# A change to a kernel

A Trainium2 kernel in raw Bass. Each change is traced through the code before it is run; then its result is given, and at the end why.

## The inputs

From the reference program:

~~~python
D_MODEL = 1024
BATCH = 1
SEQ = 256
DEPTH = 2
A_HEAD_DIM = 64
A_HEADS = D_MODEL // A_HEAD_DIM
DILATED_PAIRS = ((128, 1), (512, 4), (2048, 16))
DBLK = 128
MLA_HEADS = D_MODEL // 64
Q_RANK = 3 * D_MODEL // 8
KV_RANK = D_MODEL // 4
NOPE_DIM = 64
ROPE_DIM = 32
QK_DIM = NOPE_DIM + ROPE_DIM
V_DIM = 64
QBLK = 128
ROPE_THETA = 10000.0
N_EXPERTS = 64
N_GROUPS = 8
TOPK_GROUPS = 4
TOP_K = 6
EXPERT_DIM = D_MODEL // 4
SHARED_DIM = D_MODEL // 4
ROUTED_SCALE = 2.5
EXPERT_BLOCK = 256
NORM_EPS = 1e-6
kernel_name = 'yoco_dilated_mla_moe_adaln_block'
_drawn_inputs = setup_inputs
def setup_inputs(seed: int = 0) -> dict:
    key = jax.random.key(seed)
    ks = jax.random.split(key, 40)
    ctr = [0]
    def nxt():
        ctr[0] += 1
        return ks[ctr[0] - 1]
    f32 = jnp.float32
    D = D_MODEL
    n_a, n_b = _layer_split()
    def w(shape, fan_in, scale=1.0):
        return jax.random.normal(nxt(), shape, f32) * (scale * fan_in ** -0.5)
    def gain(shape):
        return 1.0 + 0.05 * jax.random.normal(nxt(), shape, f32)
    def small(shape, s):
        return s * jax.random.normal(nxt(), shape, f32)
    x = jax.random.normal(nxt(), (BATCH, SEQ, D), f32)
    c = jax.random.normal(nxt(), (BATCH, D), f32)
    pos = (jnp.arange(SEQ, dtype=jnp.int32)[None, :]
           + jax.random.randint(nxt(), (BATCH, 1), 0, 64, dtype=jnp.int32))
    return {
        'x': x, 'c': c, 'pos': pos,
        'ada_w': w((DEPTH, D, 6 * D), D, 0.5),
        'ada_b': small((DEPTH, 6 * D), 0.05),
        'norm1_g': gain((DEPTH, D)),
        'norm2_g': gain((DEPTH, D)),
        'a_w_qkv': w((n_a, D, 3 * A_HEADS * A_HEAD_DIM), D),
        'a_q_norm': gain((n_a, A_HEAD_DIM)),
        'a_k_norm': gain((n_a, A_HEAD_DIM)),
        'a_w_o': w((n_a, A_HEADS * A_HEAD_DIM, D), A_HEADS * A_HEAD_DIM),
        'kv_ada_w': w((D, 2 * D), D, 0.5),
        'kv_ada_b': small((2 * D,), 0.05),
        'kv_norm_g': gain((D,)),
        'kv_w_down': w((D, KV_RANK + ROPE_DIM), D),
        'kv_latent_norm': gain((KV_RANK,)),
        'kv_w_uk': w((KV_RANK, MLA_HEADS * NOPE_DIM), KV_RANK),
        'kv_w_uv': w((KV_RANK, MLA_HEADS * V_DIM), KV_RANK),
        'kv_k_norm': gain((QK_DIM,)),
        'b_w_dq': w((n_b, D, Q_RANK), D),
        'b_q_latent_norm': gain((n_b, Q_RANK)),
        'b_w_uq': w((n_b, Q_RANK, MLA_HEADS * QK_DIM), Q_RANK),
        'b_q_norm': gain((n_b, QK_DIM)),
        'b_w_o': w((n_b, MLA_HEADS * V_DIM, D), MLA_HEADS * V_DIM),
        'moe_w_router': w((DEPTH, D, N_EXPERTS), D),
        'moe_router_bias': small((DEPTH, N_EXPERTS), 0.01),
        'moe_w_gate_up': w((DEPTH, N_EXPERTS, D, 2 * EXPERT_DIM), D),
        'moe_w_down': w((DEPTH, N_EXPERTS, EXPERT_DIM, D), EXPERT_DIM),
        'moe_shared_gate_up': w((DEPTH, D, 2 * SHARED_DIM), D),
        'moe_shared_down': w((DEPTH, SHARED_DIM, D), SHARED_DIM),
    }
def setup_inputs(seed=0):
    import zlib
    import numpy as np
    out = dict(_drawn_inputs(seed))
    spreads = {}
    factors = {'kv_norm_g': 4.284,
     'kv_latent_norm': 3.358,
     'kv_k_norm': 5.584,
     'b_q_latent_norm': 4.97,
     'b_q_norm': 7.57}
    for name, (base, spread) in spreads.items():
        noise = np.random.default_rng([zlib.crc32(name.encode()), seed]).standard_normal(out[name].shape)
        drawn = base * np.exp(spread * noise) if base else spread * noise
        out[name] = __import__('jax').numpy.asarray(drawn.astype(out[name].dtype))
    for name, factor in factors.items():
        out[name] = (out[name] * factor).astype(out[name].dtype)
    return out
~~~

## The kernel

This version passes the check below. Parts that the changes do not touch are left out, as marked.

~~~python
import itertools
from contextlib import ExitStack
import numpy as np
import concourse.bass as bass
from concourse import mybir
P = 128
F32 = mybir.dt.float32
F32R = mybir.dt.float32r
I32 = mybir.dt.int32
ALU = mybir.AluOpType
ACT = mybir.ActivationFunctionType
AX_X = mybir.AxisListType.X
# ... lines 13 to 15 left out
KT = D // P
# ... lines 17 to 32 left out
ADA = 4 * 512
FIXED = 4
# ... lines 35 to 52 left out
def plan_passes():
# ... lines 54 to 56 left out
    for kind in "qqpqpqpqpxqpqpqpqpqp":
        if kind == "q":
            add_pass(*[(next(narrow), 32) for _ in range(4)])
        elif kind == "p":
            add_pass(*[(next(wide), 64) for _ in range(2)])
# ... lines 62 to 70 left out
def slots_in_turn(p):
    first = positions(p + 1)[0]
    turn = [4] + [(first + i) % 4 for i in range(4)]
    return [j % 4 if j < first else turn[(j - first) % 5] for j in range(E)]
# ... lines 75 to 79 left out
for _name, _n in (("ident", P), ("ones", P), ("quarters", 4), ("strips", 1), ("eps", 1), ("halfpi", 1),
# ... lines 81 to 94 left out
def constants():
# ... lines 96 to 102 left out
    put("ones", 1.0)
# ... lines 104 to 108 left out
    first = lambda e: E - 1 - e + 32768 * np.maximum(FIXED - e, 0)
    put("bonus_row", first(np.arange(E))[None, :])
    put("bonus_col", np.where(q < E, first(q), 0))
# ... lines 112 to 120 left out
def build(nc: bass.Bass, t: dict, out: bass.AP):
    with ExitStack() as ctx:
        sems = {}
        def sem(name):
            if name not in sems:
                sems[name] = ctx.enter_context(nc.semaphore(name))
            return sems[name]
        def sb(name, shape, dt=F32, scope=ctx):
            return scope.enter_context(nc.sbuf_tensor(name, shape, dt))
        bank = [ctx.enter_context(nc.psum_tensor(f"bank{i}", [P, 512], F32)) for i in range(8)]
# ... lines 131 to 146 left out
        csilu = sb("csilu", [P, KT])
# ... lines 148 to 151 left out
        small = sb("small", [P, 64])
        eps_c = cst[:, CO["eps"][0]:CO["eps"][1]]
        def const(name, rows=P):
            return cst[0:rows, CO[name][0]:CO[name][1]]
# ... lines 156 to 160 left out
        with ExitStack() as att:
# ... lines 162 to 172 left out
            with ExitStack() as first:
                qkn = sb("qkn", [P, 4, NT * N], scope=first)
                sq = sb("sq", [P, 2, NT * N], scope=first)
                ssq = sb("ssq", [P, 8, 8], scope=first)
                srt = sb("srt", [P, 8, 8], scope=first)
                srs = sb("srs", [P, 8, 8], scope=first)
            with ExitStack() as heads:
# ... lines 180 to 182 left out
                acc = sb("acc", [P, ADA], scope=heads)
# ... lines 184 to 266 left out
                    loads_b.append((rows_b[r:r + 1, rep * n:rep * n + n], src))
            return loads_a, loads_b
        ROWS_A, ROWS_B = rows_loads()
        chunks = []
        def chunk(name, src, k, n):
            chunks.append((name, src, k, n))
        def by_rows(w):
            return w.rearrange("(k p) n -> p k n", p=P)
        def ada_chunks(g, k0, k1):
            for k in range(k0, k1):
                src, j = (t["ada_w"][g // 3], g % 3) if g < 6 else (t["kv_ada_w"], 0)
                chunk(("ada", g, k), src.rearrange("(p k) n -> p k n", k=KT)[:, k:k + 1, j * ADA:(j + 1) * ADA], 1, ADA)
# ... lines 279 to 286 stand in the diff
            ada_chunks(g, 0, KT)
        for l in range(2):
            if l == 1:
                ada_chunks(4, 0, KT)
                kvd = by_rows(t["kv_w_down"])
                chunk(("kvd", 1, 0), kvd[:, :, 0:KVR], KT, KVR)
                chunk(("kvd", 1, 1), kvd[:, :, KVR:KVR + ROPE], KT, ROPE)
                dq = by_rows(t["b_w_dq"][0])
                chunk(("dq", 1, 0), dq[:, :, 0:256], KT, 256)
                chunk(("dq", 1, 1), dq[:, :, 256:QR], KT, QR - 256)
                chunk(("uk", 1, 0), by_rows(t["kv_w_uk"]), 2, D)
# ... lines 298 to 300 left out
            wo = by_rows(t["a_w_o"][0] if l == 0 else t["b_w_o"][0])
            for j in range(4):
                ada_chunks(ADA_IN_WO[l], 2 * j, 2 * j + 2)
                chunk(("wo", l, j), wo[:, :, j * 256:(j + 1) * 256], KT, 256)
# ... lines 305 to 307 left out
        number = {c[0]: i for i, c in enumerate(chunks)}
# ... lines 309 to 311 left out
        for l in range(2):
            a = ring_of(number[("sgu", l, 0)])
# ... lines 314 to 321 left out
        def slot(name):
            i = number[name]
# ... lines 324 to 346 left out
        def _(sp):
            def load_chunks(names):
                for name in names:
                    i = number[name]
                    _, src, k, n = chunks[i]
                    if i >= RING:
                        sp.wait_ge(sem("chunk_used"), i - RING + 1)
# ... lines 354 to 360 left out
            def gu_load(l, j, e, half):
# ... lines 362 to 364 left out
                elif GU_SLOT[j] == 4:
                    sp.wait_ge(sem("chunk_used"), number[("sgu", l, 1)] + 1)
# ... lines 367 to 392 left out
            cut = [number[("sgu", 0, 1)] + 1, len(order)]
            done = 0
            for l in range(2):
                if l == 0:
# ... lines 397 to 426 left out
                    done = number[("ada", 3, 0)]
                    load_chunks(order[9:done])
                    sp.wait_ge(sem("qkv_ps"), 12)
                else:
# ... lines 431 to 433 left out
                    load_chunks(order[done:number[("uq", 1, 0)]])
                    done = number[("uq", 1, 0)]
# ... lines 436 to 448 left out
                sp.wait_ge(sem("ada_sums"), SUMS_TURN[ADA_IN_WO[l]])
                pass_loads(l, 1)
                sp.wait_ge(sem("order"), l + 1)
                for p in range(2, NP):
                    pass_loads(l, p)
                    if p == SHARED_DOWN:
                        sp.wait_ge(sem("chunk_used"), number[("sgu", l, 1)] + 1)
# ... lines 456 to 468 left out
                if l == 0:
                    ahead = order[done:done + RING]
                    load_chunks([c for c in ahead if ring_of(number[c]) not in xg_rings])
                    sp.wait_ge(sem("routed"), 1)
                    load_chunks([c for c in ahead if ring_of(number[c]) in xg_rings])
# ... lines 474 to 478 left out
        def _(pe):
            def use(name):
                i = number[name]
                pe.wait_ge(sem(f"chunk_in{ring_of(i)}"), 16 * (i // RING + 1))
                return slot(name)
            def used(ins):
                ins.then_inc(sem("chunk_used"), 1)
            def mm(o, a, b, first, last):
                return nc.tensor.matmul(o, a, b, start=first, stop=last)
            def tr(o, a, rows=P):
                return nc.tensor.transpose(o, a, const("ident")[0:rows, 0:rows])
            def norm_transposes(n):
# ... lines 491 to 493 left out
                        for ti in range(NT):
                            k = 2 * j + kk
                            last = tr(bank[j][:, kk * N + ti * P:kk * N + (ti + 1) * P], xn[:, ti, k * P:(k + 1) * P])
                    last.then_inc(sem("xT_ps"), 1)
                if n == 3:
                    gate_half(3, 0)
                    gate_half(3, 1, 6)
                pe.wait_ge(sem("hT_dve"), 2 * n + 4)
                pe.wait_ge(sem("hT_act"), 2 * n)
            def ada_columns(g):
                pe.wait_ge(sem("row_sb"), ADA_TURN[g] + 1)
# ... lines 505 to 532 stand in the diff
            def attention(l, q_of, k_of):
                heads, pairs = H * l, H // 2 * l
                def scores(g):
                    if g >= 2:
                        pe.wait_ge(sem("s_ready"), heads + 2 * g - 2)
                    for c0, c1, kn in ((0, P, P), (P, SC, N)):
                        for h in (2 * g, 2 * g + 1):
                            last = mm(bank[h % 4][:, c0:c1], q_of(h)[:, c0:c0 + P], k_of(h)[:, 0:kn], True, True)
                    last.then_inc(sem("s_ps"), 1)
                def p_transposes(h):
                    pe.wait_ge(sem("p_norm"), heads + h + 1)
                    if h >= 2:
                        pe.wait_ge(sem("pT_sb"), heads + h - 1)
                    for c in range(3):
                        last = tr(bank[4 + h % 2][:, c * P:(c + 1) * P], p_sb[:, h % 4, c * P:(c + 1) * P])
                    last.then_inc(sem("pT_ps"), 1)
                def values(g):
                    pe.wait_ge(sem("pT_sb"), heads + 2 * g + 2)
                    if g >= 1:
                        pe.wait_ge(sem("o_sb"), pairs + g)
                    for q, c, ti in ((0, 0, 0), (1, 1, 0), (1, 2, 1)):
                        for u, h in enumerate((2 * g, 2 * g + 1)):
                            last = mm(bank[6][u * HD:(u + 1) * HD, q * P:(q + 1) * P], v_sb[:, ti, h * HD:(h + 1) * HD],
                                      pT_sb[:, h % 4, c * P:(c + 1) * P], c < 2, c != 1)
                    last.then_inc(sem("o_ps"), 1)
# ... lines 558 to 572 stand in the diff
                    if g >= 3:
                        values(g - 3)
                pe.wait_ge(sem("o_sb"), pairs + H // 2)
# ... lines 576 to 584 stand in the diff
                ada_sums(ADA_IN_WO[l])
                ada_columns(ADA_IN_WO[l])
            def experts(l):
                pe.wait_ge(sem("router_in"), 16 * 5)
                for ti in range(NT):
                    for k in range(KT):
                        last = mm(bank[4][:, ti * E:(ti + 1) * E], hT[:, k, ti * P:(ti + 1) * P], w_router[:, l, k, :],
                                  k == 0, k == KT - 1)
                last.then_inc(sem("logits"), 1)
                for j in range(4):
                    ti, half = j // 2, j % 2
                    for k in range(4):
                        last = tr(bank[j][:, k * P:(k + 1) * P], hT[:, 4 * half + k, ti * P:(ti + 1) * P])
                    last.then_inc(sem("h_ps"), 1)
                def shared_gate_up(j, f, b):
                    w = use(("sgu", l, j))
                    for k in range(KT):
                        last = mm(bank[b][:, f * N:(f + 1) * N], w[:, k, f * P:(f + 1) * P], hT[:, k, :], k == 0, k == KT - 1)
                    if f == FE // P - 1:
                        used(last)
                pe.wait_ge(sem("gate_sb"), 6 * l + 2)
# ... lines 606 to 608 left out
                mm(bank[4][:, 0:E], const("tri"), chosen[:, 0, :], True, True)
                mm(bank[4][:, E:2 * E], const("ones"), chosen[:, 0, :], True, False)
                mm(bank[4][:, E:2 * E], const("tri"), chosen[:, 1, :], False, True).then_inc(sem("ranks"), 1)
                for ti in range(NT):
                    mm(bank[5][0:E, 0:E], const("ones")[:, 0:E], chosen[:, ti, :], ti == 0, ti == NT - 1)
                for ti in range(NT):
                    last = mm(bank[5][0:E, E:E + 1], chosen[:, ti, :], const("ones")[:, 0:1], ti == 0, ti == NT - 1)
                last.then_inc(sem("counts"), 1)
                shared_gate_up(0, 1, 6)
                def gather_half(i, half, banks=(4, 7)):
                    pe.wait_ge(sem(f"sel_ready{l}"), i + 1)
                    for kk in range(4):
                        o = bank[banks[kk // 2]][:, (kk % 2) * N:(kk % 2 + 1) * N]
                        for ti in range(NT):
                            for h in (h_hi, h_lo):
                                last = mm(o, h[:, ti, 4 * half + kk, :], sel[:, ti, :], ti == 0 and h is h_hi,
                                          ti == NT - 1 and h is h_lo)
                    last.then_inc(sem(f"gath_done{l}"), 1)
                def gather_pair(p):
                    pe.wait_ge(sem(f"sel_ready{l}"), p - (NP - NP // 2 - 1))
                    for k in range(KT):
                        o = bank[4 if k < 4 else 7][:, (k % 4) * P:(k % 4 + 1) * P]
                        for ti in range(NT):
                            for h in (h_hi, h_lo):
                                last = mm(o, h[:, ti, k, :], sel[:, ti, 0:P], ti == 0 and h is h_hi, ti == NT - 1 and h is h_lo)
                    last.then_inc(sem(f"gath_done{l}"), 1)
                def gate_up(p):
# ... lines 636 to 640 left out
                    for half in range(2):
                        for j in positions(p):
                            pe.wait_ge(sem(f"gu_in{GU_SLOT[j]}{half}"), 16 * loads(GU_SLOT, l, j))
                        for k in range(half * KT // 2, (half + 1) * KT // 2):
                            for c0, w, j, _ in PASSES[p]:
                                c = P * (p % 2) + c0
                                last = mm(bank[GU_BANK[p]][c0:c0 + w, :], xg[l][p // 2 % 2][:, k, c:c + w],
                                          gu_slot[l][GU_SLOT[j]][:, k, :], k == 0, k == KT - 1)
                        last.then_inc(sem(f"gu_done{l}"), 1)
                def scatter(count, first=False, stop=False):
                    pe.wait_ge(sem(f"y_act{l}"), 2 * count)
                    pe.wait_ge(sem(f"y_dve{l}"), count)
                    for ti in range(NT):
                        for half in range(2):
                            for y in (y_hi, y_lo):
                                last = nc.tensor.matmul(bank[2 * ti + half][:, :], st[:, ti * P:(ti + 1) * P],
                                                        y[:, half * 512:(half + 1) * 512], start=first and y is y_hi,
# ... lines 658 to 669 left out
                def down(p):
# ... lines 671 to 673 left out
                    for half in range(2):
                        if half == 1 and p < NP - 2:
                            pe.wait_ge(sem(f"xg_ready{l}"), p + 3)
                        for f in range(2):
                            for c0, w, j, _ in PASSES[p]:
                                last = mm(bank[6 + half][c0:c0 + w, :], hhT[:, f, c0:c0 + w],
# ... lines 680 to 703 left out
                mm(bank[5][0:1, 128:128 + E], const("row")[0:E, :], hot[:, :], True, True).then_inc(sem("order_ps"), 1)
                mm(bank[1][0:E, 128:131], const("tri")[0:E, 0:E], flag[:, 0:3], True, False)
                mm(bank[1][0:E, 129:131], const("ones")[0:E, 0:E], flag[:, 0:2], False, False)
                mm(bank[1][0:E, 130:131], const("ones")[0:E, 0:E], flag[:, 0:1], False, True)
                mm(bank[1][0:1, 132:133], flag[:, 3:4], const("ones")[0:E, 0:1], True, True).then_inc(sem("places"), 1)
                pe.wait_ge(sem("tabT"), l + 1)
                for r in range(2):
                    for ti in range(NT):
                        last = mm(bank[0][:, (2 * r + ti) * E:(2 * r + ti + 1) * E], rtT[:, r, ti * P:(ti + 1) * P], hot[:, :],
# ... lines 713 to 717 left out
                for ti in range(NT):
                    o = bank[1][:, 256 + ti * OVER:256 + (ti + 1) * OVER]
                    mm(o, rtT[:, 0, ti * P:(ti + 1) * P], onehot[:, 4, :], True, False)
                    mm(o, const("ones")[0:E, :], onehot[:, 3, :], False, True)
                for ti in range(NT):
                    mm(bank[1][:, 384 + ti * OVER:384 + (ti + 1) * OVER], rtT[:, 1, ti * P:(ti + 1) * P], onehot[:, 4, :],
                       True, True)
                mm(bank[1][0:1, 192:192 + OVER], const("row")[0:E, :], onehot[:, 4, :], True, True).then_inc(sem("over_ps"), 1)
# ... lines 726 to 729 left out
                for p in range(1, NP):
# ... lines 731 to 739 left out
                    scatter(p, first=p == 1)
# ... lines 741 to 750 left out
                with pe.If(trips > NP):
                    with pe.Fori(NP, trips) as p:
# ... lines 753 to 757 left out
                        for k in range(KT):
                            for u in range(2):
                                last = mm(bank[5][u * C:(u + 1) * C, :], xg[l][0][:, k, u * C:(u + 1) * C],
# ... lines 761 to 765 left out
                        for half in range(2):
                            for f in range(2):
                                for u in range(2):
                                    last = mm(bank[6 + half][u * C:(u + 1) * C, :], hhT[:, f, u * C:(u + 1) * C],
# ... lines 770 to 780 left out
            def block_sums(j):
                if j:
                    pe.wait_ge(sem("mod_sb"), j)
                for s in range(2):
                    pe.wait_ge(sem(f"ada_0_in{j}{s}"), 16)
                    for k in range(2):
                        for q in range(4):
                            last = nc.tensor.matmul(bank[7][32 * q:32 * q + 1, s * N:(s + 1) * N], csilu[:, 2 * q + k:2 * q + k + 1],
# ... lines 789 to 791 left out
            def block_columns(j):
                pe.wait_ge(sem("row_sb"), j + 1)
                for m in range(4):
                    last = mm(bank[7][:, m:m + 1], ada_row[:, m * P:(m + 1) * P], const("strips"), True, True)
# ... lines 796 to 809 left out
            pe.wait_ge(sem("const_in"), 16)
            pe.wait_ge(sem("rows_in"), 16 * len(ROWS_A))
            tr(bank[0][:, 0:P], rows_a[:, :]).then_inc(sem("vcol_ps"), 1)
            pe.wait_ge(sem("csilu"), 1)
# ... lines 814 to 830 left out
            nc.tensor.transpose(bank[5][:, 0:NROWS_B], rows_b[0:NROWS_B, :], const("ident")[0:NROWS_B, 0:NROWS_B])\
# ... lines 832 to 838 left out
                        last = tr(bank[4 + c % 2][:, b2 * N + ti * P:b2 * N + (ti + 1) * P],
                                  qkn[:, c % 4, ti * N + b2 * P:ti * N + (b2 + 1) * P])
                last.then_inc(sem("qkT_ps"), 1)
            for c in range(4, 12):
                if c % 2 == 0:
                    pe.wait_ge(sem(f"qkv_in{c // 2}"), 16)
                w = qkv_w[c // 2 % 3][:, :, c % 2 * 256:c % 2 * 256 + 256]
                if c >= 5:
                    pe.wait_ge(sem("qkv_sb"), c - 4)
                for ti in range(NT):
                    for k in range(KT):
# ... lines 850 to 865 stand in the diff
            pair = lambda tt: (lambda h: tt[HD * (h % 2):HD * (h % 2) + HD, h // 2, :])
            attention(0, pair(qT), pair(kT))
            norm_transposes(1)
            experts(0)
            ada_steps(4, 0, KT)
            norm_transposes(2)
            ada_columns(4)
            for i, (name, b, n) in enumerate(((("kvd", 1, 0), 4, KVR), (("kvd", 1, 1), 5, ROPE), (("dq", 1, 0), 6, 256),
                                              (("dq", 1, 1), 7, QR - 256))):
                w = use(name)
                if b == 7:
                    pe.wait_ge(sem("mod_sb"), ADA_TURN[4] + 1)
                src = hkvT if name[0] == "kvd" else hT
                for ti in range(NT):
                    for k in range(KT):
                        last = mm(bank[b][:, ti * n:(ti + 1) * n], src[:, k, ti * P:(ti + 1) * P], w[:, k, :],
# ... lines 882 to 888 left out
            def up(name, src, kn, n, banks):
                w = use(name)
                for ti in range(NT):
                    for half, b in enumerate(banks[ti]):
                        for k in range(kn):
                            last = mm(bank[b][:, 0:n], src[:, k, ti * P:(ti + 1) * P], w[:, k, half * n:(half + 1) * n],
# ... lines 895 to 935 left out
        def _(act):
            A = ["act", 0, act]
            def after(name):
                act.wait_ge(sem("chunk_used"), number[name] + 1)
# ... lines 940 to 946 left out
            act.wait_ge(sem("c_in"), 16)
            nc.scalar.activation(csilu[:, :], c_col[:, :], ACT.Silu).then_inc(sem("csilu"), 1)
            def norm_root(n):
                if n == 0:
                    act.wait_ge(sem("x_in"), 16)
                    act.wait_ge(sem("const_in"), 16)
                else:
                    act.wait_ge(sem("x_new"), n)
                squares = junk[:, :] if n else hT[:, 0:D // N, :].rearrange("p k n -> p (k n)")
                for ti in range(NT):
                    link(A, nc.scalar.activation(squares, x[:, ti, :], ACT.Square, accum_out=small[:, ti:ti + 1]))
# ... lines 958 to 963 stand in the diff
                if g in (4, 6):
                    after(("ada", g, KT - 1))
                copy(row_of[g][:, :], bank[7][:, :]).then_inc(sem("row_sb"), 1)
            def norm(n, outs):
                norm_root(n)
                if n == 2:
                    ada_rows(4)
                act.wait_ge(sem("amp"), AMP_TURN[n])
                for j in (1, 3):
                    act.wait_ge(sem("xT_ps"), 4 * n + j + 1)
                    for a, s0, dst in outs:
                        for kk in range(2):
                            k = 2 * j + kk
                            last = nc.scalar.activation(dst[:, k, :], bank[j][:, kk * N:(kk + 1) * N], ACT.Identity,
                                                        bias=mod[:, s0 + k:s0 + k + 1], scale=amp[:, a, k:k + 1])
                    last.then_inc(sem("hT_act"), 1)
# ... lines 980 to 986 stand in the diff
                            act.wait_ge(sem("s_ready"), heads + h + 1)
                            if h >= 4:
                                act.wait_ge(sem("pT_ps"), heads + h - 3)
                            for ti, (c0, c1) in enumerate(((0, P), (P, SC))):
                                last = nc.scalar.activation(p_sb[:, h % 4, c0:c1], s_sb[:, h % 4, c0:c1], ACT.Exp,
                                                            bias=nmax[:, h, ti:ti + 1], accum_out=lsum[:, h, ti:ti + 1])
                            last.then_inc(sem("p_ready"), 1)
                    if 2 <= g < H // 2 + 2:
                        if g >= 4:
                            act.wait_ge(sem("o_ps"), pairs + g - 3)
                        for h in (2 * g - 4, 2 * g - 3):
                            act.wait_ge(sem("pT_ps"), heads + h + 1)
                            copy(pT_sb[:, h % 4, :], bank[4 + h % 2][:, 0:SC]).then_inc(sem("pT_sb"), 1)
# ... lines 1000 to 1005 stand in the diff
                nc.scalar.activation(score[:, :, :].rearrange("p t e -> p (t e)"), bank[4][:, 0:NT * E], ACT.Sigmoid)\
                    .then_inc(sem("score"), 1)
                for j in range(4):
                    act.wait_ge(sem("h_ps"), 4 * l + j + 1)
                    copy(interleaved(h_hi, j), in_order(bank[j])).then_inc(sem("h_act"), 1)
                def gathered(i, half, banks=(4, 7)):
                    act.wait_ge(sem(f"gath_done{l}"), 2 * i + half + 1)
                    for b in (1, 0):
                        k = 4 * half + 2 * b
                        last = copy(xg[l][i % 2][:, k:k + 2, :].rearrange("p k c -> p (k c)"), bank[banks[b]][:, :])
                    last.then_inc(sem(f"xg_ready{l}"), 1)
# ... lines 1017 to 1038 left out
                    y_high(p)
                act.wait_ge(sem("table"), l + 1)
                trips = act.value_load(tab_i[0:1, ITEMS:ITEMS + 1], min_val=NP, max_val=NP + OVER // 2)
                with act.If(trips > NP):
                    with act.Fori(NP, trips) as p:
                        act.wait_ge(sem(f"gath_done{l}"), p + 1)
                        for b, k in ((7, 4), (4, 0)):
                            last = copy(xg[l][0][:, k:k + 4, 0:P], bank[b][:, :].rearrange("p (k c) -> p k c", c=P))
                        last.then_inc(sem(f"xg_ready{l}"), 1)
                        silu(p, 5)
                        y_high(p)
            for j in range(4):
# ... lines 1051 to 1058 stand in the diff
                        act.wait_ge(sem("ssq"), c - 1)
                    nc.scalar.activation(sq[:, c % 2, :], bank[QKV_BANK[c % 5]][:, :], ACT.Square).then_inc(sem("sq"), 1)
                    act.wait_ge(sem("ssq"), c + 1)
                    nc.scalar.activation(srt[:, c, :], ssq[:, c, :], ACT.Sqrt, bias=eps_c, scale=1.0 / HD)\
                        .then_inc(sem("srt"), 1)
                if c >= 4:
                    b = c - 4
                    act.wait_ge(sem("qkT_ps"), b + 1)
                    src = bank[4 + b % 2][:, :]
                    if b < 4:
                        copy(qT[:, 2 * b:2 * b + 2, :].rearrange("p k n -> p (k n)"), src, scale=qk_gain[:, 0:1])\
# ... lines 1070 to 1075 stand in the diff
            act.wait_ge(sem("angles"), 1)
            for a in range(2):
                last = nc.scalar.activation(ang[:, 4 + a, :, :], ang[:, 2 + a, :, :], ACT.Sin)
            last.then_inc(sem("sines"), 1)
            norm(2, ((2, 48, hT), (4, 96, hkvT)))
            act.wait_ge(sem("lat_raw"), 1)
            for ti in range(NT):
                nc.scalar.activation(junk[:, 512 + ti * ROPE:512 + (ti + 1) * ROPE], kpe[:, ti, :], ACT.Square, accum_out=small[:, 12 + ti:13 + ti])
                link(A, nc.scalar.activation(junk[:, 0:KVR], lat_kv[:, ti, :], ACT.Square, accum_out=small[:, 8 + ti:9 + ti]))
            nc.scalar.activation(small[:, 14:16], small[:, 8:10], ACT.Sqrt, bias=eps_c, scale=1.0 / KVR)\
                .then_inc(sem("lat_rt"), 1)
            act.wait_ge(sem("lat_raw"), 2)
            for ti in range(NT):
                link(A, nc.scalar.activation(junk[:, 0:QR], lat_q[:, ti, :], ACT.Square, accum_out=small[:, 10 + ti:11 + ti]))
            nc.scalar.activation(small[:, 16:18], small[:, 10:12], ACT.Sqrt, bias=eps_c, scale=1.0 / QR)\
# ... lines 1091 to 1109 left out
            def qk_root(n):
                act.wait_ge(sem("qk_ss"), n + 1)
                r = slice(0, 32) if n == 0 else slice(8 * n - 8, 8 * n)
                nc.scalar.activation(hs_row(3 if n == 0 else 2)[:, r], hs_row(1 if n == 0 else 0)[:, r], ACT.Sqrt, bias=eps_c,
# ... lines 1114 to 1128 left out
            for g in range(8):
                act.wait_ge(sem("mT_ps"), 2 * g + 1)
                copy(qT[0:QK, 2 * g:2 * g + 2, :].rearrange("p k n -> p (k n)"), bank[g % 2][0:QK, :], scale=qk_gain[0:QK, 1:2])\
                    .then_inc(sem("mT_act"), 1)
            attention(1)
            norm(3, ((3, 72, hT),))
            experts(1)
        @block.vector
        def _(dve):
            V = ["dve", 0, dve]
            v = nc.vector
            def after(name):
# ... lines 1141 to 1146 stand in the diff
                dve.wait_ge(sem("ada_ps"), ADA_TURN[g] + 1)
                v.tensor_tensor(mod[:, 16 * g:16 * g + 16], bank[7][:, 0:16], bias, ALU.add).then_inc(sem("mod_sb"), 1)
                dve.wait_ge(sem("mod_sb"), ADA_TURN[g] + 1)
                if a is not None:
                    v.scalar_tensor_tensor(out=amp[:, a, :], in0=mod[:, s0:s0 + 8], scalar=1.0, in1=gain, op0=ALU.add,
                                           op1=ALU.mult).then_inc(sem("amp"), 1)
            def gate_half(n, half, b=7):
                dve.wait_ge(sem("gate_in"), 32 * (n // 2 + 1))
                dve.wait_ge(sem("gate_ps"), 2 * n + half + 1)
                gh = gate[:, n % 2, half * 512:(half + 1) * 512]
                v.tensor_tensor(gh, bank[b][:, :], gh, ALU.add).then_inc(sem("gate_sb"), 1)
            def ada_step(g, k):
                i = number[("ada", g, k)]
                if k == 0 and g != 1:
                    dve.wait_ge(sem("ada_sums"), SUMS_TURN[g] - 1)
                dve.wait_ge(sem(f"chunk_in{ring_of(i)}"), 16 * (i // RING + 1))
                w = slot(("ada", g, k))[:, 0, :]
                if k == 0:
                    ins = v.tensor_scalar(acc[:, :], w, csilu[:, 0:1], None, ALU.mult)
                else:
                    ins = v.scalar_tensor_tensor(out=acc[:, :], in0=w, scalar=csilu[:, k:k + 1], in1=acc[:, :], op0=ALU.mult,
                                                 op1=ALU.add)
                ins.then_inc(sem("chunk_used"), 1)
                dve.wait_ge(sem("chunk_used"), i + 1)
            def norm_scale(n):
                dve.wait_ge(sem("x_rt"), n + 1)
                link(V, v.reciprocal(small[:, 4:6], small[:, 2:4]))
                for ti in range(NT):
                    v.tensor_scalar(xn[:, ti, :], x[:, ti, :], small[:, 4 + ti:5 + ti], None, ALU.mult)\
# ... lines 1176 to 1179 left out
                    modulation(3, 2, 56, col("norm1_g", 8, 8))
                if n == 3:
                    modulation(5, 3, 80, col("norm2_g", 8, 8))
                dve.wait_ge(sem("amp"), AMP_TURN[n])
                for j in (0, 2):
                    dve.wait_ge(sem("xT_ps"), 4 * n + j + 1)
                    for a, s0, dst in outs:
                        for kk in range(2):
                            k = 2 * j + kk
                            last = v.tensor_scalar(dst[:, k, :], bank[j][:, kk * N:(kk + 1) * N], amp[:, a, k:k + 1],
                                                   mod[:, s0 + k:s0 + k + 1], ALU.mult, ALU.add)
                    last.then_inc(sem("hT_dve"), 1)
# ... lines 1192 to 1202 stand in the diff
                        dve.wait_ge(sem("s_ps"), pairs + g + 1)
                        if g >= 2:
                            dve.wait_ge(sem("p_ready"), heads + 2 * g - 2)
                        if l == 0:
                            for h in both:
                                slope = float(np.exp2(np.float32(-8.0 * (h + 1) / H)))
                                last = v.scalar_tensor_tensor(out=s_sb[:, h % 4, :], in0=negrel[:, :], scalar=slope,
                                                              in1=bank[h % 4][:, 0:SC], op0=ALU.mult, op1=ALU.add)
                            link(V, last)
                        for h in both:
                            src, mask = (s_sb[:, h % 4, :], const("logcount")) if l == 0 else (bank[h % 4], const("causal"))
                            for ti, (c0, c1) in enumerate(((0, P), (P, SC))):
# ... lines 1215 to 1229 left out
                dve.wait_ge(sem("gate_sb"), 4 * l + 2)
                for c in range(4):
                    for k in (2 * c, 2 * c + 1):
                        ada_step(ADA_IN_WO[l], k)
                    after(("wo", l, c))
# ... lines 1235 to 1241 left out
            def experts(l):
# ... lines 1243 to 1293 left out
                def slots_from_1(n, w):
                    return const("slot1")[:, 0:w].unsqueeze(1).unsqueeze(1).broadcast_to([P, NT, n, w])
# ... lines 1296 to 1309 left out
                v.scalar_tensor_tensor(out=keys[:, 0, :], in0=bank[5][0:E, 0:E], scalar=float(E), in1=const("bonus_row", E),
                                       op0=ALU.mult, op1=ALU.add)
                v.tensor_copy(count[:, 0:1], bank[5][0:E, E:E + 1])
                link(V, v.scalar_tensor_tensor(out=count[:, 1:2], in0=bank[5][0:E, E:E + 1], scalar=float(E),
                                               in1=const("bonus_col", E), op0=ALU.mult, op1=ALU.add))
                link(V, v.tensor_scalar(keys[:, 1, :], keys[:, 0, :], count[:, 1:2], None, ALU.is_gt))
                link(V, v.tensor_reduce(rank[:, 0:1], keys[:, 1, :], AX_X, ALU.add))
                v.tensor_scalar(hot[:, :], const("rank_of", E), rank[:, 0:1], None, ALU.is_equal)
# ... lines 1318 to 1338 left out
                for c in range(3):
                    last = v.tensor_scalar(onehot[:, c, :], const("iota", E), place[:, c:c + 1], flag[:, c:c + 1],
# ... lines 1341 to 1410 left out
                dve.wait_ge(sem("gate_sb"), 4 * l + 4)
# ... lines 1412 to 1434 left out
                    k = 2 * j + kk
                    last = v.tensor_scalar(hT[:, k, :], bank[XT_BANK[j]][:, kk * N:(kk + 1) * N], amp[:, 0, k:k + 1], mod[:, k:k + 1],
                                           ALU.mult, ALU.add)
                last.then_inc(sem("hT_dve"), 1)
            dve.wait_ge(sem("vcol_ps"), 2)
            link(V, v.tensor_copy(vcol[:, P:NROWS], bank[5][:, 0:NROWS_B]))
            link(V, v.memset(qk_gain[:, 1:2], QK ** -0.5))
            link(V, v.tensor_tensor(qk_gain[:, 0:1], col("a_q_norm"), col("a_k_norm"), ALU.mult))
            link(V, v.tensor_scalar(qk_gain[:, 0:1], qk_gain[:, 0:1], HD ** -0.5, None, ALU.mult))
            link(V, v.scalar_tensor_tensor(out=qk_gain[0:HD, 1:2], in0=col("b_q_norm", rows=HD), scalar=QK ** -0.5,
                                           in1=col("kv_k_norm", rows=HD), op0=ALU.mult, op1=ALU.mult))
# ... lines 1446 to 1460 stand in the diff
                    link(V, v.tensor_copy(pos_qf[:, :], pos_q[:, :]))
                    v.tensor_scalar(negrel[:, 0:P], pos_kf[:, 0:P], pos_qf[:, 0:1], None, ALU.subtract)
                    link(V, v.tensor_scalar(negrel[:, P:SC], pos_kf[:, :], pos_qf[:, 1:2], None, ALU.subtract))
                if c < 8:
# ... lines 1465 to 1471 stand in the diff
                        dve.wait_ge(sem("qkT_ps"), c - 3)
                    v.tensor_tensor(qkn[:, c % 4, :].rearrange("p (g d) -> p g d", d=HD),
                                    bank[QKV_BANK[c % 5]][:, :].rearrange("p (g d) -> p g d", d=HD),
                                    srs[:, c, :].unsqueeze(2).broadcast_to([P, 8, HD]), ALU.mult).then_inc(sem("qkv_sb"), 1)
                else:
                    dve.wait_ge(sem("qkv_ps"), c + 1)
                    v.tensor_copy(v_sb[:, :, (c - 8) * N:(c - 7) * N], bank[QKV_BANK[c % 5]][:, :].rearrange("p (t n) -> p t n", t=NT))\
                        .then_inc(sem("qkv_sb"), 1)
                for g, k in turns:
                    ada_step(g, k)
            attention(0)
            norm(1, ((1, 24, hT),))
            experts(0)
            for ti in range(NT):
                link(V, v.tensor_scalar(ang[:, 0, ti, :], const("inv"), pos_qf[:, ti:ti + 1], None, ALU.mult))
# ... lines 1487 to 1505 left out
            for n, (lat, s0) in enumerate(((lat_kv, 14), (lat_q, 16))):
                dve.wait_ge(sem("lat_rt"), n + 1)
                link(V, v.reciprocal(small[:, s0 + 4:s0 + 6], small[:, s0:s0 + 2]))
                for ti in range(NT):
                    last = v.tensor_scalar(lat[:, ti, :], lat[:, ti, :], small[:, s0 + 4 + ti:s0 + 5 + ti], None, ALU.mult)
# ... lines 1511 to 1533 left out
            v.tensor_tensor(hs_rs[:, 1, :, :], hs_rs[:, 1, :, :], small[:, 12:14].unsqueeze(2).broadcast_to([P, NT, H]), ALU.add)\
# ... lines 1535 to 1576 left out
            gate_half(3, 0)
            gate_half(3, 1, 6)
# ... lines 1579 to 1599 left out
~~~

## The check

Each version is built for the chip and then run in the instruction-level simulator with its race detector on. The run must end, and the outputs must be finite and agree with the reference within bounds. A version can fail by a data race, a semaphore race, a deadlock, NaN or inf, wrong values, a read of memory that it has not written, or a refusal by the build. The simulator fills memory that was never written with NaN and refuses most reads of bytes that still belong to an earlier tile. The race detector takes semaphore waits and drains, with what follows from them, as order. Queue order serves between TensorE's matmuls and transposes, except in the row-tile case below; on another engine it does not order a compute instruction's write after an earlier compute instruction's read, whatever the distance. It also counts as data races, when nothing orders them, two engines on one PSUM bank and 32-partition quadrant, reads included; two matmuls from different row tiles of one tiling mode into one bank and quadrant; and two Pool instructions in which different Q7 cores both read or both write the same 16 partitions, the cores being counted from each operand's start partition. A wait on an engine's compute instruction covers its earlier compute instructions. Most reads of SBUF or PSUM bytes last written under another tensor's name are refused, padding included.

## Change 1, to the kernel above

~~~diff
--- before.py
+++ after.py
@@ -279,8 +279,7 @@
         ADA_IN_WO = (3, 5)
         ADA_TURN = {1: 4, 2: 5, 6: 6, 3: 7, 4: 8, 5: 9}
         AMP_TURN = {1: 5, 2: 7, 3: 8}
-        SUMS_TURN = {1: 1, 2: 2, 6: 3, 3: 4, 5: 5}
-        BY_SUMS = {1: KT, 2: KT, 6: 4, 3: KT, 5: KT}
+        SUMS_TURN = {1: 1, 2: 2, 3: 3, 5: 4}
         GATES_BY = {1: 0, 2: 2, 6: 4, 3: 4, 4: 4, 5: 6}
         GATE_GROUP = (1, 2, 4, 5)
         for g in (1, 2, 6):
@@ -505,28 +504,28 @@
                 for m in range(4):
                     last = mm(bank[7][:, m:m + 13:4], row_of[g][:, m * P:(m + 1) * P], const("quarters"), True, True)
                 last.then_inc(sem("ada_ps"), 1)
-            def ada_sums(g, stop=True):
+            def ada_sums(g):
                 pe.wait_ge(sem("mod_sb"), ADA_TURN[g])
                 pe.wait_ge(sem("gate_sb"), GATES_BY[g])
-                pe.wait_ge(sem("chunk_used"), number[("ada", g, BY_SUMS[g] - 1)] + 1)
+                pe.wait_ge(sem("chunk_used"), number[("ada", g, KT - 1)] + 1)
                 for q in range(4):
-                    last = mm(bank[7][32 * q:32 * q + 1, :], const("ones")[:, 0:1], acc[:, q * 512:(q + 1) * 512], True, stop)
+                    last = mm(bank[7][32 * q:32 * q + 1, :], const("ones")[:, 0:1], acc[:, q * 512:(q + 1) * 512], True, True)
                 last.then_inc(sem("ada_sums"), 1)
-            def ada_steps(g, k0, k1, first=0):
+            def ada_steps(g, k0, k1):
                 if k0 == 0:
                     pe.wait_ge(sem("mod_sb"), ADA_TURN[g])
                     pe.wait_ge(sem("gate_sb"), GATES_BY[g])
                 for k in range(k0, k1):
                     w = use(("ada", g, k))
                     for q in range(4):
-                        last = mm(bank[7][32 * q:32 * q + 1, :], csilu[:, k:k + 1], w[:, 0, q * 512:(q + 1) * 512], k == first,
+                        last = mm(bank[7][32 * q:32 * q + 1, :], csilu[:, k:k + 1], w[:, 0, q * 512:(q + 1) * 512], k == 0,
                                   k == KT - 1)
                     used(last)
             def gate_half(n, half, b=7):
                 g = GATE_GROUP[n]
                 q = 2 * (n % 2) + half
                 pe.wait_ge(sem("mod_sb"), ADA_TURN[g] + 1)
-                if b == 7:
+                if n != 1 and b == 7:
                     pe.wait_ge(sem("gate_sb"), 2 * n + half)
                 mm(bank[b][:, :], const("quarters")[:, q:q + 1].broadcast_to([P, P]), row_of[g][:, :], True, True)\
                     .then_inc(sem("gate_ps"), 1)
@@ -558,15 +557,19 @@
                 for g in range(H // 2 + 3):
                     if g < H // 2:
                         scores(g)
-                        if g < 2:
-                            gate_half(2 * l + 1 - l, g)
-                        if l == 0 and g == 2:
-                            ada_sums(6, stop=False)
-                            ada_steps(6, 4, 6, first=None)
-                        if l == 0 and g == 3:
-                            ada_steps(6, 6, KT, first=None)
-                        if l == 0 and g == 4:
-                            ada_columns(6)
+                        if l == 0 and g == 0:
+                            ada_columns(2)
+                        if l == 0 and g == 1:
+                            gate_half(1, 0, 6)
+                            gate_half(1, 1, 7)
+                        if l == 0 and 3 <= g < 8:
+                            ada_steps(6, *((0, 1), (1, 3), (3, 5), (5, 7), (7, 8))[g - 3])
+                        if l == 1 and g < 2:
+                            gate_half(2, g)
+                    if g == 3:
+                        pe.wait_ge(sem("gate_sb"), 2 * l + 4)
+                    if l == 0 and g == 8:
+                        ada_columns(6)
                     if 2 <= g < H // 2 + 2:
                         p_transposes(2 * g - 4)
                         p_transposes(2 * g - 3)
@@ -576,9 +579,9 @@
                 for c in range(4):
                     w = use(("wo", l, c))
                     for ti in range(NT):
-                        if ti == 1:
-                            pe.wait_ge(sem("chunk_used"), number[("wo", l, c)])
                         for k in range(KT):
+                            if ti == 1 and k == KT - 1:
+                                pe.wait_ge(sem("chunk_used"), number[("wo", l, c)])
                             last = mm(bank[WO_BANK[c]][:, ti * N:(ti + 1) * N], hT[:, k, ti * P:(ti + 1) * P], w[:, k, :],
                                       k == 0, k == KT - 1)
                     used(last)
@@ -850,16 +853,14 @@
                         last = mm(bank[QKV_BANK[c % 5]][:, ti * N:(ti + 1) * N], hT[:, k, ti * P:(ti + 1) * P], w[:, k, :],
                                   k == 0, k == KT - 1)
                 last.then_inc(sem("qkv_ps"), 1)
-                if c == 6:
+                if c == 7:
                     ada_sums(1)
-                if c == 7:
+                if c == 8:
                     ada_columns(1)
-                if c in (8, 9):
-                    gate_half(0, c - 8)
-                if c == 10:
+                if c in (9, 10):
+                    gate_half(0, c - 9)
+                if c == 11:
                     ada_sums(2)
-                if c == 11:
-                    ada_columns(2)
                 qk_transposes(c - 4)
             pe.wait_ge(sem("qkv_sb"), 12)
             pe.wait_ge(sem("qkT_sb"), 8)
@@ -958,6 +959,8 @@
                 nc.scalar.activation(small[:, 2:4], small[:, 0:2], ACT.Sqrt, bias=eps_c, scale=1.0 / D)\
                     .then_inc(sem("x_rt"), 1)
             norm_root(0)
+            def root_table():
+                nc.scalar.activation(small[:, 20:21], small[:, 21:22], ACT.Sqrt)
             def ada_rows(g):
                 if g in SUMS_TURN:
                     act.wait_ge(sem("ada_sums"), SUMS_TURN[g])
@@ -980,7 +983,7 @@
             def attention(l):
                 heads, pairs = H * l, H // 2 * l
                 for g in range(H // 2 + 3):
-                    if l == 0 and g == 4:
+                    if l == 0 and g == 8:
                         ada_rows(6)
                     if g < H // 2:
                         for h in (2 * g, 2 * g + 1):
@@ -1000,6 +1003,7 @@
                     if g >= 3:
                         act.wait_ge(sem("o_ps"), pairs + g - 2)
                         copy(hT[:, g - 3, :], bank[6][:, 0:N]).then_inc(sem("o_sb"), 1)
+                root_table()
                 ada_rows(ADA_IN_WO[l])
             def experts(l):
                 act.wait_ge(sem("logits"), l + 1)
@@ -1051,8 +1055,8 @@
                 act.wait_ge(sem("ada_0_used"), j + 1)
                 copy(ada_row[:, :], bank[7][:, :]).then_inc(sem("row_sb"), 1)
             for c in range(12):
-                if c in (7, 11):
-                    ada_rows(c // 4)
+                if c == 8:
+                    ada_rows(1)
                 if c < 8:
                     act.wait_ge(sem("qkv_ps"), c + 1)
                     if c >= 2:
@@ -1070,6 +1074,7 @@
                             .then_inc(sem("qkT_sb"), 1)
                     else:
                         copy(kT[:, 2 * b - 8:2 * b - 6, :].rearrange("p k n -> p (k n)"), src).then_inc(sem("qkT_sb"), 1)
+            ada_rows(2)
             attention(0)
             norm(1, ((1, 24, hT),))
             experts(0)
@@ -1141,6 +1146,7 @@
                 dve.wait_ge(sem("chunk_used"), number[name] + 1)
             def flat(a):
                 return a.rearrange("p a b -> p (a b)")
+            v.memset(small[:, :], 0.0)
             v.memset(bank[7][:, :], 0.0).then_inc(sem("bank_zero"), 1)
             def modulation(g, a=None, s0=None, gain=None):
                 bias = col("kv_ada_b", 0, 16) if g == 6 else col("ada_b", 16 * g, 16)
@@ -1192,11 +1198,14 @@
             def attention(l):
                 heads, pairs = H * l, H // 2 * l
                 for g in range(H // 2 + 1):
-                    if g == 0 and l == 0:
+                    if g == 1 and l == 0:
                         modulation(2, 1, 32, col("norm2_g", 0, 8))
-                    if g in (1, 2):
-                        gate_half(l + 1, g - 1)
-                    if g == 5 and l == 0:
+                    if g == 2 and l == 0:
+                        gate_half(1, 0, 6)
+                        gate_half(1, 1, 7)
+                    if g in (1, 2) and l == 1:
+                        gate_half(2, g - 1)
+                    if g == 8 and l == 0:
                         modulation(6, 4, 104, col("kv_norm_g", 0, 8))
                     if g < H // 2:
                         both = (2 * g, 2 * g + 1)
@@ -1446,15 +1455,14 @@
             dve.wait_ge(sem("csilu"), 1)
             chunks_1_2 = [(g, k) for g in (1, 2) for k in range(KT)]
             BY_DVE = {c: chunks_1_2[c:c + 1] for c in range(4)}
-            BY_DVE.update({c: chunks_1_2[2 * c - 4:2 * c - 2] for c in range(4, 8)})
-            BY_DVE[8], BY_DVE[9] = chunks_1_2[12:15], chunks_1_2[15:16]
-            BY_DVE[10], BY_DVE[11] = [(6, k) for k in range(3)], [(6, 3)]
+            BY_DVE.update({4: chunks_1_2[4:6], 5: chunks_1_2[6:8]})
+            BY_DVE.update({c: chunks_1_2[2 * c - 6:2 * c - 4] for c in range(7, 11)})
             for c in range(12):
-                turns = iter(BY_DVE[c])
-                if c == 8:
+                turns = iter(BY_DVE.get(c, ()))
+                if c == 9:
                     modulation(1)
-                if c in (9, 10):
-                    gate_half(0, c - 9)
+                if c in (10, 11):
+                    gate_half(0, c - 10)
                 if c == 6:
                     dve.wait_ge(sem("mask_in"), 16 * 3)
                     link(V, v.tensor_copy(pos_kf[:, :], pos_k[:, :]))
@@ -1465,7 +1473,8 @@
                     dve.wait_ge(sem("sq"), c + 1)
                     v.tensor_reduce(ssq[:, c, :], sq[:, c % 2, :].rearrange("p (g d) -> p g d", d=HD), AX_X, ALU.add)\
                         .then_inc(sem("ssq"), 1)
-                    ada_step(*next(turns))
+                    if c < 6:
+                        ada_step(*next(turns))
                     dve.wait_ge(sem("srt"), c + 1)
                     link(V, v.reciprocal(srs[:, c, :], srt[:, c, :]))
                     if c >= 4:
~~~

### Trace

1. Hunks in order.
- Tables: `SUMS_TURN` loses group 6, becoming {1:1, 2:2, 3:3, 5:4}; `BY_SUMS` goes.
- PE helpers: `ada_sums` always stops; `ada_steps` starts its sum at k == 0; `gate_half` with n == 1 drops its `gate_sb` wait. Bank 7.
- PE attention: `ada_columns(2)` at g 0, gates of n=1 into banks 6 and 7 at g 1, group 6 entirely on PE at g 3..7, a `gate_sb` wait at g 3, `ada_columns(6)` at g 8.
- PE wo: the `chunk_used` wait moves to the last k of ti 1.
- PE qkv: sums(1) at c 7, columns(1) at c 8, gates at c 9 and 10, sums(2) at c 11.
- ACT: new `root_table()` reads `small[:, 21:22]` and writes `small[:, 20:21]`. Rows(6) goes to g 8, `root_table()` comes before the wo rows, rows(1) at c 8, rows(2) after the loop.
- DVE: new `v.memset(small[:, :], 0.0)` first; modulation(2), the gates and modulation(6) move; `BY_DVE` is redistributed.

2. Sums turns. DVE `ada_step(g, 0)` for g != 1 waits `ada_sums` >= `SUMS_TURN[g] - 1`: group 2 waits 1, group 3 waits 2, group 5 waits 3. PE issues sums for 1, 2, 3, 5, giving 1, 2, 3, 4. The values agree, and `acc` is not overwritten before the previous sum has read it.

3. Does the qkv loop still advance? DVE steps: c 0..3 do chunks 0..3, c 4 does 4 and 5, c 5 does 6 and 7, c 6 none, c 7 does 8 and 9, c 10 does 14 and 15. The guarded `next(turns)` runs only for c < 6, where every list has an element. PE sums(1) at c 7 needs chunk (1,7), finished at DVE c 5; DVE chunk (2,0) at c 7 needs that sum, which PE issues after its c 7 matmuls. ACT rows(1) at c 8 needs the same sum. PE columns(1) at c 8 waits `row_sb` 5. DVE modulation(1) at c 9 waits `ada_ps` 5. PE gate(0,1) at c 10 waits `gate_sb` 1, raised at the top of DVE c 10. PE sums(2) at c 11 waits `gate_sb` 2 (top of DVE c 11, which needs only `gate_ps` 2) and chunk (2,7) from DVE c 10. No cycle.

4. ACT rows(2) now follows c 11, whose last wait is `qkT_ps` 8. PE issues sums(2) before `qk_transposes(7)`, so both are available. PE then waits `qkv_sb` 12 and `qkT_sb` 8, neither of which needs columns(2). Columns(2) at g 0 waits `row_sb` 6, which rows(2) raises.

5. Gates of n=1. PE g 1 waits `mod_sb` 6; DVE raises it at its g 1, after `ada_ps` 6. `gate_half(1, 1, 7)` overwrites bank 7 only after modulation(2) read it, by that same wait. Bank 6: does anything else use it? PE passed `qkv_sb` 12, which covers the qkv reads by DVE, and `values(0)` at g 3 follows the new wait `gate_sb` >= 4. DVE raises 3 and 4 at its g 2, before its work on scores(2), from `gate_ps` 4, which PE raised at g 1. Scores(3) needs only `s_ready` 4, from DVE g 1. For layer 1 the wait is 6, and the gates of n=2 bring the count to 6. It holds.

6. Group 6 on PE: `(0,1),(1,3),(3,5),(5,7),(7,8)` at g 3..7 covers k 0..7 once. The first waits `mod_sb` 6 and `gate_sb` 4, so bank 7 is free. Start occurs at k 0 and stop at k 7; the four q outputs lie in separate quadrants, whose written bits the Trainium skill's PSUM page keeps apart per bank and quadrant. `chunk_used` increments by PE follow DVE's (2,7), because sums(2) waited for it. ACT rows(6) at g 8 waits chunk (6,7), and reaching g 8 takes `o_ps` 5, from `values(4)` at PE g 7. Columns(6) at g 8 waits `row_sb` 7; DVE modulation(6) at g 8 waits `ada_ps` 7. PE needs nothing from DVE g 8 before that point. DVE (3,0) comes after modulation(6), so the counter stays ordered. The RING size and the SP order around it are partly left out.

7. The wo wait sits before the last matmul of the chunk, which carries the increment; the increment is still ordered after `number[("wo", l, c)]`. Nothing is lost.

8. `root_table()` in layer 0: who wrote column 21? Only the new memset; ACT is by then well past DVE increments such as `p_norm`'s chain and `ssq`. Value 0, sqrt 0, finite. In layer 1, DVE's `small[:, s0 + 4:s0 + 6]` with s0 = 16 wrote 20:22 after `lat_rt` 2, which also orders it after the earlier ACT write of 20. The latent scaling reads 20 and 21 long before attention(1) ends, and ACT's waits there follow DVE. A reciprocal of a root is positive, so the sqrt is finite.

9. The memset itself covers all 64 columns:
`v.memset(small[:, :], 0.0)`
`v.memset(bank[7][:, :], 0.0).then_inc(sem("bank_zero"), 1)`
Column 0..3 writers are on ACT: in `norm_root(0)`, `ACT.Square, accum_out=small[:, ti:ti + 1]`, then the Sqrt into `small[:, 2:4]`. What orders these after the DVE memset? The printed waits before them on ACT are `c_in` 16, `x_in` 16 and `const_in` 16. All are load completions; none comes from DVE. `csilu` is raised by ACT itself. The only signal covering the memset is `bank_zero` (or later DVE increments), and no printed ACT line waits on it ahead of `norm_root(0)`. ACT's first printed DVE wait is `ssq` in the c loop, or what stands in the block-row loop, both later than `norm_root(0)`.

10. Could a load carry the order? `c_in`, `x_in` and `const_in` loads need nothing from DVE in the printed lines; DVE is not a DMA issuer here. ACT lines 940 to 946 and the early SP lines are left out, so a `bank_zero` wait there is not excluded, but before the change ACT had no use for one: its bank 7 copies follow `ada_0_used` from PE. Since the engines run independently (the Trainium skill's architecture overview), the memset write and the ACT writes to `small[:, 0:4]` are unordered. DVE's own wait on `x_rt` orders ACT before the later DVE reciprocal, not the memset before ACT.

11. Weighing: the counters, banks and loops of the rescheduling hold as far as printed. The unordered write pair on `small` at kernel start is met before any of them and on every schedule, as the detector judges by semaphore order. In time the memset would probably finish first, so values would be right, but the forecast is a data race between the DVE memset of `small` and the ACT accumulator and root writes.

Verdict before the run: it fails with a data race (chance of passing: 9 in 100).

### Result

The version failed with a data race.

~~~text
RaceCondition: Single-core race (core 0)
WRITE(small) without proper synchronization with prior op WRITE(small) which is DVE instruction #1, but this WRITE is only synchronized with DVE instructions through #0.
Prior Instruction I-10227 : DVE Memset out=[dt.float32@small_set:[[64, 128], [1, 64]]] mode=Const constant=0 
Current Instruction I-9300 : ACT Activation wait:S[const_in]>=16 out=[dt.float32@hT_set:[[2048, 128], [1, 1024]], dt.float32@small_set:[[64, 128], [1, 1]]] in=[dt.float32@x_set:[[2048, 128], [1, 1024]], 0, 1, 0] func=ActivationFunctionType.Square  update:S[chain_act]++1
~~~

## Trying a fix

Step 9 of the trace found it: DVE instruction #1 is `v.memset(small[:, :], 0.0)`, and the ACT Square waiting `const_in` >= 16 writes one `small` column through `accum_out`. ACT is synchronized with DVE only through #0. Only column 21 needs the zero.

~~~diff
--- before.py
+++ after.py
@@ -1147,5 +1147,5 @@
             def flat(a):
                 return a.rearrange("p a b -> p (a b)")
-            v.memset(small[:, :], 0.0)
+            v.memset(small[:, 21:22], 0.0)
             v.memset(bank[7][:, :], 0.0).then_inc(sem("bank_zero"), 1)
             def modulation(g, a=None, s0=None, gain=None):
~~~

The memset then shares no byte with `small[:, 0:4]`, which `norm_root(0)` writes. Column 21 stays initialised for `root_table()`, and `ssq` and `s_ready` order the memset before that read. DVE rewrites columns 20 and 21 only after `lat_rt` 2. No counter changes. The remaining risk is a left-out reader of another column, or a fault in the rescheduled gates, chunk ring or row buffers that the early race hid. Chance of passing: 85 in 100.

The patched version passed the check.

The run confirms that with the memset narrowed to column 21 the race is gone and no left-out line needs another column zeroed; the patched version was not run on a chip. The patch cures the fault: the two writes no longer share a byte, and no wait was added. It gives up only the zeroing of the other 63 columns. The rescheduling and `root_table()` stay; no hunk was tested alone. A wait on ACT for `bank_zero` >= 1 ahead of `norm_root(0)` would also order the two writes, because a wait on an engine's compute instruction covers its earlier compute instructions; that was not run.

## Why change 1 failed

The deciding rule is in the check's statement: between engines, only waits and drains, with what follows from them, are order. Before the change DVE wrote nothing in `small` ahead of `norm_root(0)`, in the printed lines, and its `v.reciprocal(small[:, 4:6], small[:, 2:4])` waits for `x_rt`.

On a chip the Trainium skill's architecture overview says that engines run in parallel and that unsynchronised access to the same memory is a real hazard. A late memset would zero a sum of squares. The memset is tiny and early while ACT waits for loads, so it would likely land first; not run.

The trace in hindsight. The forecast was right, and by the real cause. Step 9 decided it, and it holds. The recount agrees: sums turns 1 to 4, chunks 8 and 9 at c 7 and 14 and 15 at c 10, `gate_sb` 4 and 6, `ada_ps` 7.

Step 10 left open a `bank_zero` wait in left-out ACT lines; the message closes that doubt, since ACT had no wait that reached the memset. Steps 6 and 10 rested partly on unprinted SP and ACT lines. The patched version keeps the whole rescheduling of steps 2 to 7, and the `root_table()` of step 8, so its pass agrees with their closings under this check.

To carry over. When a change adds an initialising write over a whole shared scratch tensor, list every other engine's first read or write of any of its columns and find the wait that orders it after the new write; a wait on a load does not cover another engine's memset unless the load itself is ordered after that memset.
